# A change to a kernel

A Trainium2 kernel in Tile for eight cores. Each change is traced through the code before it is run; then its result is given, and at the end why.

## The inputs

From the reference program:

~~~python
D_MODEL = 1024
BATCH = 1
SEQ = 256
DEPTH = 1
HEAD_DIM = 64
HEADS_DIFF = 4
HEADS_MOBA = 8
N_HEADS_TOTAL = HEADS_DIFF + HEADS_MOBA
DIFF_WIDTH = HEADS_DIFF * 2 * HEAD_DIM
MOBA_WIDTH = HEADS_MOBA * HEAD_DIM
MIX_WIDTH = DIFF_WIDTH + MOBA_WIDTH
IN_PROJ_WIDTH = 3 * MIX_WIDTH
DIFF_Q_BLOCK = 128
MOBA_BLOCK = 256
MOBA_TOPK = 3
MOBA_Q_CHUNK = 16
NUM_BUCKETS = 32
MAX_DISTANCE = 2048
N_GROUPS = 4
EXPERTS_PER_GROUP = 8
N_EXPERTS = N_GROUPS * EXPERTS_PER_GROUP
EXPERTS_PER_TOKEN = 2
EXPERT_HIDDEN = 256
DISPATCH_CHUNK = 256
RMS_EPS = 1e-6
NEG_INF = -1e30
kernel_name = 'hybrid_diffattn_moba_hier_moe'
_drawn_inputs = setup_float32
def setup_float32(seed: int = 0) -> dict:
    key = jax.random.key(0)
    ks = jax.random.split(key, 20)
    f32 = jnp.float32
    def nrm(k, shape, scale):
        return jax.random.normal(k, shape, f32) * scale
    def gain(k, shape):
        return 1.0 + 0.05 * jax.random.normal(k, shape, f32)
    return {
        'x': nrm(ks[0], (BATCH, SEQ, D_MODEL), 1.0),
        'norm1_g': gain(ks[1], (DEPTH, D_MODEL)),
        'w_in': nrm(ks[2], (DEPTH, D_MODEL, IN_PROJ_WIDTH), D_MODEL ** -0.5),
        'diff_q_g': gain(ks[3], (DEPTH, HEAD_DIM)),
        'diff_k_g': gain(ks[4], (DEPTH, HEAD_DIM)),
        'lambda_q1': nrm(ks[5], (DEPTH, HEAD_DIM), 0.1),
        'lambda_k1': nrm(ks[6], (DEPTH, HEAD_DIM), 0.1),
        'lambda_q2': nrm(ks[7], (DEPTH, HEAD_DIM), 0.1),
        'lambda_k2': nrm(ks[8], (DEPTH, HEAD_DIM), 0.1),
        'diff_sub_g': gain(ks[9], (DEPTH, 2 * HEAD_DIM)),
        'moba_q_g': gain(ks[10], (DEPTH, HEAD_DIM)),
        'moba_k_g': gain(ks[11], (DEPTH, HEAD_DIM)),
        'rel_bias': nrm(ks[12], (NUM_BUCKETS, N_HEADS_TOTAL), 0.5),
        'w_out': nrm(ks[13], (DEPTH, MIX_WIDTH, D_MODEL), MIX_WIDTH ** -0.5),
        'norm2_g': gain(ks[14], (DEPTH, D_MODEL)),
        'router_group': nrm(ks[15], (DEPTH, D_MODEL, N_GROUPS), D_MODEL ** -0.5),
        'router_expert': nrm(ks[16], (DEPTH, N_GROUPS, D_MODEL, EXPERTS_PER_GROUP), D_MODEL ** -0.5),
        'w_gate': nrm(ks[17], (DEPTH, N_EXPERTS, D_MODEL, EXPERT_HIDDEN), D_MODEL ** -0.5),
        'w_up': nrm(ks[18], (DEPTH, N_EXPERTS, D_MODEL, EXPERT_HIDDEN), D_MODEL ** -0.5),
        'w_down': nrm(ks[19], (DEPTH, N_EXPERTS, EXPERT_HIDDEN, D_MODEL), EXPERT_HIDDEN ** -0.5),
    }
def setup_float32(seed=0):
    import zlib
    import numpy as np
    out = dict(_drawn_inputs(seed))
    spreads = {}
    factors = {'lambda_q1': 8.0, 'moba_q_g': 3.675, 'moba_k_g': 3.434}
    for name, (base, spread) in spreads.items():
        noise = np.random.default_rng([zlib.crc32(name.encode()), seed]).standard_normal(out[name].shape)
        drawn = base * np.exp(spread * noise) if base else spread * noise
        out[name] = __import__('jax').numpy.asarray(drawn.astype(out[name].dtype))
    for name, factor in factors.items():
        out[name] = (out[name] * factor).astype(out[name].dtype)
    return out
def setup_inputs():
    return {k: jnp.asarray(v).astype(jnp.bfloat16) for k, v in setup_float32(0).items()}
~~~

## The kernel

This version passes the check below.

~~~python
import contextlib
import math
import numpy as np
from concourse import bass, mybir
from concourse.masks import make_identity
F32 = mybir.dt.float32
F16 = mybir.dt.float16
BF16 = mybir.dt.bfloat16
ACT = mybir.ActivationFunctionType
ALU = mybir.AluOpType
AX = mybir.AxisListType
N_CORES = 8
TOK = 256
D = 1024
KT = 8
SLOTS = 32
CAP = 32
EPL = 4
EPS = 1e-6
NEG = -1e30
LAMBDA_INIT = 0.8 - 0.6 * math.exp(0.0)
ALL = ("core_a", "core_b", "hbm")
def input_shard_spec():
    return {
        "w_in": (None, None, "core_a"),
        "w_gate": (None, ALL, None, None),
        "w_up": (None, ALL, None, None),
        "w_down": (None, ALL, None, None),
    }
def _t5_bucket(n):
    n = np.maximum(n, 0)
    nf = np.maximum(n, 1).astype(np.float32)
    large = 16 + (np.log(nf / np.float32(16)) / np.float32(math.log(2048 / 16)) * np.float32(16)).astype(np.int32)
    return np.where(n < 16, n, np.minimum(large, 31))
def _bucket_onehot():
    b = np.zeros((33, 384), np.float16)
    dist = 255 - np.arange(384)
    bk = _t5_bucket(dist)
    for j in range(32):
        b[j] = (bk == j) & (dist >= 0)
    b[32] = dist < 0
    return b
P_ISD, P_NISD, P_EXPO, P_ISD8, P_NISD8, P_END = 0, 1, 2, 3, 4, 5
def _core_table():
    t = np.zeros((N_CORES, 128, P_END), np.float32)
    for c in range(N_CORES):
        isd = 1.0 if c < 4 else 0.0
        t[c, :, P_ISD] = isd
        t[c, :, P_NISD] = 1.0 - isd
        t[c, :, P_EXPO] = -0.5 * isd
        t[c, :, P_ISD8] = 0.125 * isd
        t[c, :, P_NISD8] = 0.125 * (1.0 - isd)
    return t.reshape(N_CORES * 128, P_END)
def kernel(tc, ins, outs):
    nc = tc.nc
    out = outs[0]
    group = [list(range(N_CORES))]
    x, w_in, w_out = ins["x"], ins["w_in"], ins["w_out"]
    oh33_d = nc.inline_tensor(_bucket_onehot(), name="const_oh")
    core_d = nc.inline_tensor(_core_table(), name="core_table")
    with (
        tc.sbuf_pool(name="sb", bufs=1) as sb,
        tc.psum_pool(name="pj", bufs=1) as pj,
        tc.psum_pool(name="ps", bufs=7) as ps,
        tc.manual_schedule(),
        contextlib.ExitStack() as stack,
    ):
        T2 = range(2)
        def one(name, shape=(128, 512), dt=F32):
            return ps.tile(list(shape), dt, name=name, tag="b")
        def mm(o, l, r, first, last=True):
            nc.tensor.matmul(o, l, r, start=first, stop=last, skip_group_check=True)
        idt = sb.tile([128, 128], F16, name="idt")
        blkt = sb.tile([128, 128], F16, name="blkt")
        trit = sb.tile([128, 128], F16, name="trit")
        jmt = sb.tile([128, 128], F16, name="jmt")
        iot = sb.tile([128, SLOTS], F16, name="iot")
        oh33 = sb.tile([33, 384], F16, name="oh33")
        ctab = sb.tile([128, P_END], F32, name="ctab")
        xt = sb.tile([128, 2, D], BF16, name="xt")
        win = sb.tile([128, 3, KT, 128], BF16, name="win")
        rb = sb.tile([33, 12], BF16, name="rb")
        g1 = sb.tile([128, 8], BF16, name="g1")
        g2 = sb.tile([128, 8], BF16, name="g2")
        gq4 = sb.tile([128, 4], BF16, name="gq4")
        subg = sb.tile([128, 1], BF16, name="subg")
        lamt = sb.tile([1, 4, 64], BF16, name="lamt")
        g2r = sb.tile([8, 128], BF16, name="g2r")
        g2f = sb.tile([128, 8], F32, name="g2f")
        rtE = sb.tile([128, 4, 64], BF16, name="rtE")
        rtG = sb.tile([128, 8, 4], BF16, name="rtG")
        wout = sb.tile([128, KT, 128], BF16, name="wout")
        wor = sb.tile([128, D], BF16, name="wor")
        dz = sb.tile([128, 512], BF16, name="dz")
        nc.vector.memset(dz[:], 0.0)
        extra = sb.tile([128, 2, D], BF16, name="extra")
        nc.vector.memset(extra[:], 0.0)
        identb = sb.tile([128, 128], BF16, name="identb")[:]
        lam_names = ["lambda_q1", "lambda_q2", "lambda_k1", "lambda_k2"]
        gq_names = ["diff_q_g", "diff_k_g", "moba_q_g", "moba_k_g"]
        wv = w_in[0].rearrange("(p k) (s c) -> s p k c", p=128, s=3)
        nc.sync.dma_start(out=xt[:, 0], in_=x[0, 0:128, :])
        pid_a = nc.scalar.partition_id()
        nc.sync.dma_start(out=g1[:], in_=ins["norm1_g"][0].rearrange("(p k) -> p k", k=8))
        nc.sync.dma_start(out=xt[:, 1], in_=x[0, 128:256, :])
        nc.gpsimd.memset(rb[:], NEG)
        nc.sync.dma_start(out=oh33[:], in_=oh33_d[:, :])
        nc.gpsimd.dma_start(out=rb[0:32, :], in_=ins["rel_bias"][:, :])
        make_identity(nc, identb)
        off_a = (pid_a % 4) * 128
        nc.scalar.dma_start(out=win[:, 0], in_=wv[0][:, :, bass.ds(off_a, 128)])
        nc.scalar.preload_act_table_set("natural_log_exp_and_others")
        pid_s = nc.sync.partition_id()
        off_s = (pid_s % 4) * 128
        my_cols = bass.ds(pid_s * 128, 128)
        nc.sync.dma_start(out=win[:, 1], in_=wv[1][:, :, bass.ds(off_s, 128)])
        nc.sync.dma_start(out=ctab[:], in_=core_d[my_cols, :])
        nc.sync.dma_start(out=win[:, 2], in_=wv[2][:, :, bass.ds(off_s, 128)])
        pid_v = nc.vector.partition_id()
        for i in range(4):
            nc.gpsimd.dma_start(out=gq4[:, i:i + 1], in_=bass.AP(tensor=ins[gq_names[i]], offset=0, ap=[[0, 2], [1, 64], [1, 1]]))
        for i in range(4):
            nc.gpsimd.dma_start(out=lamt[:, i], in_=ins[lam_names[i]][0:1, :])
        nc.gpsimd.dma_start(out=subg[:], in_=ins["diff_sub_g"][0].rearrange("(p o) -> p o", o=1))
        nc.gpsimd.dma_start(out=g2[:], in_=ins["norm2_g"][0].rearrange("(p k) -> p k", k=8))
        nc.gpsimd.memset(jmt[:], 0.0)
        nc.gpsimd.affine_select(out=jmt[:], in_=jmt[:], compare_op=ALU.not_equal, fill=1.0, base=-127, pattern=[[1, 128]], channel_multiplier=1)
        pid_g = nc.gpsimd.partition_id()
        ya_y = [sb.tile([128, 8, 128], F16, name=f"yall{t}") for t in T2]
        wpa = sb.tile([128, 8, 36], F16, name="wpa")
        ssa = [sb.tile([128, 8, 1], F32, name=f"ssa{t}") for t in T2]
        x1a = [sb.tile([128, 8, 128], F16, name=f"x1a{t}") for t in T2]
        ya0 = sb.tile([128, 8, 2, 64], BF16, name="ya0")
        fa0 = sb.tile([128, 2, 8, 64], BF16, name="fa0")
        ya = [sb.tile([128, 8, 64], BF16, name=f"ya1{t}") for t in T2]
        fa = [sb.tile([128, 8, 64], BF16, name=f"fa1{t}") for t in T2]
        bufs = [b[:] for b in [wout, wpa, ya0, fa0] + ssa + ya_y + x1a + ya + fa]
        cc = stack.enter_context(tc.collective(replica_groups=group, shared_outs=bufs, sems=14))
        sems = list(cc.sems)
        def gather_to(dst, src):
            s = sems.pop()
            cc.remote_dma_broadcast_einops(dst, src, remote_sem=s, repeat="R p f -> S p R f")
            return s, dst
        def scatter_to(dst, src):
            s = sems.pop()
            cc.remote_dma_broadcast_einops(dst, src, remote_sem=s, rearrange="R p S c -> S p R c")
            return s, dst
        def arrive(h):
            cc.wait_inc(h[0], 16, acquire=[h[1]])
        junkp = pj.tile([128, 512], F32, name="junkp", tag="j")
        lamp = junkp[:, 448:450]
        def warm(n, cols=448):
            for _ in range(n):
                nc.tensor.matmul(junkp[:, 0:cols], dz[:, 0:128], dz[:, 0:cols], start=True, stop=True)
        ones = sb.tile([128, 128], F16, name="ones")
        nc.vector.memset(ones[:], 1.0)
        qz = sb.tile([128, 2, TOK], F16, name="qz")
        nc.vector.memset(qz[:], 0.0)
        ve = sb.tile([128, 2, 2, 129], F16, name="ve")
        nc.vector.memset(ve[:, :, :, 128:129], 1.0)
        onef = sb.tile([1, 128], F32, name="onef")
        nc.vector.memset(onef[:], 1.0)
        eps = sb.tile([128, 1], F32, name="eps")
        nc.vector.memset(eps[:], EPS)
        eps128 = sb.tile([128, 1], F32, name="eps128")
        nc.vector.memset(eps128[:], 128 * EPS)
        nc.vector.memset(blkt[:], 0.0)
        for i in T2:
            nc.vector.memset(blkt[64 * i:64 * i + 64, 64 * i:64 * i + 64], 1.0 / 64)
        nc.vector.tensor_copy(idt[:], identb)
        ident, blk = idt[:], blkt[:]
        tri, jmat, iota = trit[:], jmt[:], iot[:]
        warm(5)
        xv = xt[:].rearrange("p t (c k) -> p t k c", k=8)
        hT = sb.tile([128, KT, TOK], F16, name="hT")
        xT = sb.tile([128, 2, KT, 128], BF16, name="xT")
        ss1 = sb.tile([128, 2], F32, name="ss1")
        junk = sb.tile([128, D], F32, name="junk")
        g1f = sb.tile([128, 8], F32, name="g1f")
        rb16 = sb.tile([33, 16], BF16, name="rb16")
        rb2 = sb.tile([33, 2], BF16, name="rb2")
        urow = sb.tile([2, 384], BF16, name="urow")
        bias = sb.tile([128, 2, 256], BF16, name="bias")
        tpd = [one(f"tpd{t}", (128, 5, 128), BF16) for t in T2]
        tpa = [one(f"tpa{t}", (128, 3, 128), BF16) for t in T2]
        def x_transposes(t):
            for k in range(5):
                nc.tensor.transpose(tpd[t][:, k], xv[:, t, k], identb)
            for k in range(3):
                nc.tensor.transpose(tpa[t][:, k], xv[:, t, 5 + k], identb)
        def x_gain(t):
            ts = slice(t * 128, (t + 1) * 128)
            nc.vector.tensor_tensor(hT[:, 0:5, ts], tpd[t][:], g1f[:, 0:5].unsqueeze(2).to_broadcast([128, 5, 128]), ALU.mult)
            for k in range(3):
                nc.scalar.activation(hT[:, 5 + k, ts], tpa[t][:, k], ACT.Copy, scale=g1f[:, 5 + k:6 + k])
        nc.scalar.activation(junk[:], xt[:, 0], ACT.Square, accum_out=ss1[:, 0:1])
        nc.vector.tensor_copy(g1f[:], g1[:])
        x_transposes(0)
        x_gain(0)
        nc.vector.tensor_copy(rb16[:, 0:8].rearrange("p (h j) -> p h j", j=2), rb[:, 0:4].unsqueeze(2).to_broadcast([33, 4, 2]))
        nc.vector.tensor_copy(rb16[:, 8:16], rb[:, 4:12])
        nc.vector.tensor_copy(rb2[:], rb16[:, bass.ds(pid_v * 2, 2)])
        x_transposes(1)
        x_gain(1)
        up = one("up", (2, 384))
        nc.tensor.matmul(up[:], rb2[:], oh33[:], start=True, stop=True)
        nc.scalar.activation(urow[:], up[:], ACT.Copy)
        junkd = sb.tile([128, D], F32, name="junkd")
        nc.vector.scalar_tensor_tensor(junkd[:], xt[:, 1], 1.0, xt[:, 1], ALU.mult, ALU.mult, accum_out=ss1[:, 1:2])
        for j in T2:
            row = urow[j:j + 1, :]
            windows = bass.AP(tensor=row.tensor, offset=row.offset, ap=[list(row.ap[0]), [1, 128], [1, 256]])
            nc.sync.dma_start(out=bias[:, j], in_=windows)
        nc.sync.dma_start(out=wor[:], in_=w_out[0, my_cols, :])
        nc.sync.dma_start(out=rtE[:].rearrange("p g (k e) -> p g k e", k=8), in_=ins["router_expert"][0].rearrange("g (p k) e -> p g k e", k=8))
        nc.sync.dma_start(out=rtG[:], in_=ins["router_group"][0].rearrange("(p k) g -> p k g", k=8))
        nc.sync.dma_start(out=g2r[:].rearrange("k (j c) -> k j c", j=2), in_=ins["norm2_g"][0].rearrange("(j k c) -> k j c", j=2, k=8))
        wgu, wd = [], []
        for e in range(EPL):
            wgu.append(sb.tile([128, KT, 2, 256], BF16, name=f"wgu{e}"))
            wd.append(sb.tile([128, 2, D], BF16, name=f"wd{e}"))
        pieces = []
        for e in range(EPL):
            for wi, nm in enumerate(("w_gate", "w_up")):
                for j in range(2):
                    src = ins[nm][0, e, j * 512:(j + 1) * 512, :].rearrange("(k c) f -> c k f", k=8)
                    pieces.append((wgu[e][64 * j:64 * j + 64, :, wi], src))
        for n in range(2):
            for e in range(EPL):
                src = ins["w_down"][0, e].rearrange("(m p) c -> p m c", p=128)
                w = 256 if (n, e) == (1, EPL - 1) else 512
                for c in range(n * 512, n * 512 + 512, w):
                    pieces.append((wd[e][:, :, c:c + w], src[:, :, c:c + w]))
        issued = []
        def load_pieces(n, after=None):
            for _ in range(n):
                o_, i_ = pieces[len(issued)]
                d = nc.sync.dma_start(out=o_, in_=i_)
                behind = [issued[-4]] if len(issued) >= 4 else []
                for b in behind + ([after] if after is not None else []):
                    tc.add_manual_dep(d.ins, b.ins.name, mybir.DependencyInfo(mybir.DependencyClass.Sync, mybir.DependencyReason.DATA), reason="pace weight loads")
                issued.append(d)
        load_pieces(9)
        vmask = sb.tile([128, 2, 128], F32, name="vmask")
        lprod = sb.tile([1, 2, 64], F32, name="lprod")
        lsum = sb.tile([1, 2], F32, name="lsum")
        lexp = sb.tile([128, 2], F32, name="lexp")
        nlam = sb.tile([128, 3], F32, name="nlam")
        lr1 = sb.tile([128, 2], F32, name="lr1")
        rs1 = sb.tile([128, 2], F32, name="rs1")
        ub = sb.tile([128, 2], BF16, name="ub")
        gm1 = sb.tile([128, 1], F32, name="gm1")
        gm2 = sb.tile([128, 1], F32, name="gm2")
        gqk = sb.tile([128, 1], F32, name="gqk")
        ygain = sb.tile([128, 1], F32, name="ygain")
        sq = sb.tile([128, 2, TOK], BF16, name="sq")
        rsq = sb.tile([128, 2, TOK], F32, name="rsq")
        kn = sb.tile([128, TOK], F16, name="kn")
        rg = sb.tile([128, KT, 36], F16, name="rg")
        nc.vector.tensor_scalar(ub[:], ss1[:], EPS / D, EPS * EPS, ALU.mult, ALU.add)
        for t in T2:
            nc.vector.tensor_copy(xT[:, t, 0:5], tpd[t][:])
        for t in T2:
            nc.vector.tensor_copy(xT[:, t, 5:8], tpa[t][:])
        qp = one("qp", (128, TOK))
        for k in range(KT):
            nc.tensor.matmul(qp[:], win[:, 0, k], hT[:, k], start=(k == 0), stop=(k == KT - 1))
        nc.scalar.activation(sq[:, 0], qp[:], ACT.Square)
        kp = one("kp", (128, TOK))
        for k in range(6):
            nc.tensor.matmul(kp[:], win[:, 1, k], hT[:, k], start=(k == 0), stop=False)
        msq = one("msq", (128, TOK))
        for t in T2:
            mm(msq[:, t * 128:(t + 1) * 128], ub[:, t:t + 1].to_broadcast([128, 128]), ident, t == 0)
        mm(msq[:], blk, sq[:, 0], False)
        for k in range(6, KT):
            nc.tensor.matmul(kp[:], win[:, 1, k], hT[:, k], start=False, stop=(k == KT - 1))
        nc.scalar.activation(rsq[:, 0], msq[:], ACT.Ln)
        nc.scalar.activation(rsq[:, 0], rsq[:, 0], ACT.Exp, scale=-0.5)
        nc.vector.tensor_tensor(gm1[:], gq4[:, 0:1], gq4[:, 1:2], ALU.mult)
        nc.vector.tensor_tensor(gm2[:], gq4[:, 2:3], gq4[:, 3:4], ALU.mult)
        nc.vector.tensor_scalar(gm1[:], gm1[:], ctab[:, P_ISD8:P_ISD8 + 1], None, ALU.mult)
        nc.vector.scalar_tensor_tensor(gqk[:], gm2[:], ctab[:, P_NISD8:P_NISD8 + 1], gm1[:], ALU.mult, ALU.add)
        msk = one("msk", (128, TOK))
        for t in T2:
            mm(msk[:, t * 128:(t + 1) * 128], ub[:, t:t + 1].to_broadcast([128, 128]), ident, t == 0)
        nc.scalar.activation(sq[:, 1], kp[:], ACT.Square)
        mm(msk[:], blk, sq[:, 1], False)
        for j in T2:
            p0 = 64 * j
            nc.vector.scalar_tensor_tensor(qz[p0:p0 + 64, j], qp[p0:p0 + 64], gqk[p0:p0 + 64], rsq[p0:p0 + 64, 0], ALU.mult, ALU.mult)
        nc.scalar.activation(rsq[:, 1], msk[:], ACT.Ln)
        nc.scalar.activation(rsq[:, 1], rsq[:, 1], ACT.Exp, scale=-0.5)
        nc.scalar.activation(lr1[:], ss1[:], ACT.Ln, bias=eps[:], scale=1.0 / D)
        nc.scalar.activation(rs1[:], lr1[:], ACT.Exp, scale=-0.5)
        nc.vector.tensor_tensor(kn[:], kp[:], rsq[:, 1], ALU.mult)
        nc.gpsimd.memset(vmask[:], 1.0)
        nc.gpsimd.tensor_copy(vmask[:, 0, 64:128], ctab[:, P_ISD:P_ISD + 1].to_broadcast([128, 64]))
        nc.gpsimd.tensor_copy(vmask[:, 1, 0:64], ctab[:, P_ISD:P_ISD + 1].to_broadcast([128, 64]))
        nc.gpsimd.tensor_tensor(lprod[:], lamt[:, 0:2], lamt[:, 2:4], ALU.mult)
        lj = sb.tile([1, 2, 64], F32, name="lj")
        for i in T2:
            nc.scalar.activation(lj[:, i], lprod[:, i], ACT.Copy, accum_out=lsum[:, i:i + 1])
        nc.gpsimd.tensor_tensor(
            rg[:, :, 0:32].rearrange("p k (g e) -> p k g e", g=4), rtE[:].rearrange("p g (k e) -> p k g e", k=8),
            g2[:].unsqueeze(2).unsqueeze(3).to_broadcast([128, 8, 4, 8]), ALU.mult)
        nc.gpsimd.tensor_tensor(rg[:, :, 32:36], rtG[:], g2[:].unsqueeze(2).to_broadcast([128, 8, 4]), ALU.mult)
        nc.gpsimd.tensor_scalar(ygain[:], subg[:], (1.0 - LAMBDA_INIT) * math.sqrt(128.0), ctab[:, P_ISD:P_ISD + 1], ALU.mult, ALU.mult)
        nc.gpsimd.tensor_tensor(ygain[:], ygain[:], ctab[:, P_NISD:P_NISD + 1], ALU.add)
        ho = sems.pop()
        for j in T2:
            cc.remote_dma_broadcast_einops(
                wout[:, :, j * 64:(j + 1) * 64], wor[:, j * 512:(j + 1) * 512].rearrange("p (s c) -> p s c", s=8),
                remote_sem=ho, rearrange="R p S c -> S p R c")
        nc.gpsimd.memset(trit[:], 1.0)
        nc.gpsimd.affine_select(out=trit[:], in_=trit[:], compare_op=ALU.is_ge, fill=0.0, base=0, pattern=[[1, 128]], channel_multiplier=-1)
        nc.gpsimd.affine_select(out=trit[:], in_=trit[:], compare_op=ALU.not_equal, fill=-512.0, base=0, pattern=[[1, 128]], channel_multiplier=-1)
        nc.gpsimd.iota(iot[:], pattern=[[1, SLOTS]], base=-512, channel_multiplier=0, allow_small_or_imprecise_dtypes=True)
        vp = [one(f"vp{t}", (128, 128)) for t in T2]
        for t in T2:
            for k in range(KT):
                mm(vp[t][:], hT[:, k, t * 128:(t + 1) * 128], win[:, 2, k], k == 0, k == KT - 1)
        S0 = one("S0", (128, 2, 128))
        S1 = one("S1", (128, 2, 256))
        mm(S0[:], jmat, bias[:, :, 128:256], True)
        mm(S1[:], jmat, bias[:], True)
        ST0 = one("ST0", (128, 2, 128))
        for j in T2:
            mm(ST0[:, j], bias[:, j, 128:256], jmat, j == 0)
        for j in T2:
            mm(S0[:, j], qz[:, j, 0:128], kn[:, 0:128], False)
        for j in T2:
            mm(S1[:, j], qz[:, j, 128:256], kn[:], False)
        nmax = sb.tile([128, 2, 2], F16, name="nmax")
        nc.vector.scalar_tensor_tensor(ve[:, :, 0, 0:128], vp[0][:].unsqueeze(1).to_broadcast([128, 2, 128]), rs1[:, 0:1], vmask[:], ALU.mult, ALU.mult)
        nc.vector.tensor_reduce(nmax[:, 0], S0[:], AX.X, ALU.max, negate=True)
        nc.vector.tensor_reduce(nmax[:, 1], S1[:], AX.X, ALU.max, negate=True)
        ST1 = one("ST1", (128, 2, 2, 128))
        for j in T2:
            mm(ST0[:, j], kn[:, 0:128], qz[:, j, 0:128], False)
        for j in T2:
            for kt in T2:
                mm(ST1[:, j, kt], bias[:, j, kt * 128:(kt + 1) * 128], jmat, j == 0 and kt == 0)
        for j in T2:
            for kt in T2:
                mm(ST1[:, j, kt], kn[:, kt * 128:(kt + 1) * 128], qz[:, j, 128:256], False)
        for j in T2:
            mm(ST0[:, j], nmax[:, 0, j:j + 1].to_broadcast([128, 128]), ident, False)
        wtp = [one(f"wtp{i}", (128, 4, 128), BF16) for i in T2]
        worT = sb.tile([128, KT, 128], BF16, name="worT")
        worv = wor[:].rearrange("p (c k) -> p k c", k=8)
        for k in range(4):
            nc.tensor.transpose(wtp[0][:, k], worv[:, k], identb)
        for j in T2:
            mm(ST1[:, j], nmax[:, 1, j:j + 1].to_broadcast([128, 128]), ident.unsqueeze(1).to_broadcast([128, 2, 128]), False)
        for k in range(4):
            nc.tensor.transpose(wtp[1][:, k], worv[:, 4 + k], identb)
        E0 = sb.tile([128, 2, 128], F16, name="E0")
        E1 = sb.tile([128, 2, 2, 128], F16, name="E1")
        nc.scalar.activation(E0[:], ST0[:], ACT.Exp)
        nc.tensor.matmul(lamp, onef[:], lsum[:], start=True, stop=True)
        nc.scalar.activation(lexp[:], lamp, ACT.Exp)
        nc.gpsimd.tensor_scalar(nlam[:, 0:1], lexp[:, 1:2], lexp[:, 0:1], -LAMBDA_INIT, ALU.subtract, ALU.add)
        nc.gpsimd.tensor_scalar(nlam[:, 1:2], nlam[:, 0:1], ctab[:, P_ISD:P_ISD + 1], ctab[:, P_NISD:P_NISD + 1], ALU.mult, ALU.add)
        nc.scalar.activation(E1[:], ST1[:], ACT.Exp)
        nc.vector.scalar_tensor_tensor(ve[:, :, 1, 0:128], vp[1][:].unsqueeze(1).to_broadcast([128, 2, 128]), rs1[:, 1:2], vmask[:], ALU.mult, ALU.mult)
        nc.vector.tensor_copy(worT[:, 0:4], wtp[0][:])
        O = [[one(f"O{t}{j}", (128, 129)) for j in T2] for t in T2]
        for j in T2:
            mm(O[0][j][:], E0[:, j], ve[:, j, 0], True)
        warm(1)
        for j in T2:
            for kt in T2:
                mm(O[1][j][:], E1[:, j, kt], ve[:, j, kt], kt == 0)
        o0 = sb.tile([128, 2, 129], F32, name="o0")
        rinv = sb.tile([128, 2, 2], F32, name="rinv")
        ratio = sb.tile([128, 2], F32, name="ratio")
        ot = sb.tile([128, 2, 128], F32, name="ot")
        oj = sb.tile([128, 2, 128], F32, name="oj")
        oss = sb.tile([128, 2], F32, name="oss")
        yn = sb.tile([128, 2, 128], F16, name="yn")
        lo = sb.tile([128, 2], F32, name="lo")
        ro = sb.tile([128, 2], F32, name="ro")
        yT = sb.tile([128, 2, 128], F16, name="yT")
        Lp = [one(f"Lp{t}", (128, 36)) for t in T2]
        yps = [one(f"yps{t}", (128, 128), F16) for t in T2]
        wpp = one("wpp", (128, 36))
        wpm = sb.tile([128, 36], F16, name="wpm")
        def sub_norm(t):
            nc.vector.reciprocal(rinv[:, t, 1:2], O[t][1][:, 128:129])
            nc.vector.scalar_tensor_tensor(ratio[:, t:t + 1], o0[:, t, 128:129], nlam[:, 1:2], rinv[:, t, 1:2], ALU.mult, ALU.mult)
            nc.vector.scalar_tensor_tensor(ot[:, t], O[t][1][:, 0:128], ratio[:, t:t + 1], o0[:, t, 0:128], ALU.mult, ALU.add)
            nc.vector.reciprocal(rinv[:, t, 0:1], o0[:, t, 128:129])
            nc.vector.scalar_tensor_tensor(oj[:, t], ot[:, t], rinv[:, t, 0:1], ot[:, t], ALU.mult, ALU.mult, accum_out=oss[:, t:t + 1])
            nc.scalar.activation(lo[:, t:t + 1], oss[:, t:t + 1], ACT.Ln, bias=eps128[:], scale=rinv[:, t, 0:1])
            nc.scalar.activation(ro[:, t:t + 1], lo[:, t:t + 1], ACT.Exp, scale=ctab[:, P_EXPO:P_EXPO + 1])
        def y_out(t):
            nc.vector.tensor_scalar(yn[:, t], ot[:, t], ro[:, t:t + 1], rinv[:, t, 0:1], ALU.mult, ALU.mult)
            nc.tensor.transpose(yps[t][:], yn[:, t], ident)
            return nc.vector.tensor_scalar(yT[:, t], yps[t][:], ygain[:], None, ALU.mult)
        nc.scalar.activation(o0[:, 0], O[0][0][:], ACT.Copy)
        nc.scalar.activation(o0[:, 1], O[1][0][:], ACT.Copy)
        nc.scalar.activation(worT[:, 4:8], wtp[1][:], ACT.Copy)
        sub_norm(0)
        sub_norm(1)
        for t in T2:
            for k in range(KT):
                mm(Lp[t][:], xT[:, t, k], rg[:, k], k == 0)
        for k in range(KT):
            nc.tensor.matmul(wpp[:], worT[:, k], rg[:, k], start=(k == 0), stop=(k == KT - 1))
        nc.vector.tensor_copy(wpm[:], wpp[:])
        warm(5)
        y_out(0)
        warm(2)
        y_done = y_out(1)
        g2p = one("g2p", (128, 8), BF16)
        nc.tensor.transpose(g2p[:], g2r[:], identb[0:8, 0:8])
        nc.scalar.activation(g2f[:], g2p[:], ACT.Copy)
        warm(3)
        load_pieces(2, y_done)
        hy = [gather_to(ya_y[0][:], yT[:, 0])]
        hw = gather_to(wpa[:], wpm[:])
        hy.append(gather_to(ya_y[1][:], yT[:, 1]))
        xs = sb.tile([128, 2, 128], BF16, name="xs")
        nc.vector.tensor_copy(xs[:].rearrange("p t (j c) -> p t j c", j=2), xt[:].rearrange("p t (j c) -> p t j c", j=2)[:, :, :, bass.ds(pid_v * 64, 64)])
        zt = [one(f"zt{t}", (128, 128)) for t in T2]
        for t in T2:
            mm(zt[t][:], identb, xs[:, t], True)
        x1s = sb.tile([128, 2, 128], F32, name="x1s")
        x1m = sb.tile([128, 2, 128], F16, name="x1m")
        ssm = sb.tile([128, 2], F32, name="ssm")
        gm = sb.tile([128, 2], F32, name="gm")
        pen = sb.tile([128, 2, 4], F32, name="pen")
        me = sb.tile([128, 2, 32], F32, name="me")
        v8 = sb.tile([128, 2, 8], F32, name="v8")
        M = sb.tile([128, 2, EPL], F16, name="M")
        L = sb.tile([128, 2, 4], F32, name="L")
        ss2 = sb.tile([128, 2], F32, name="ss2")
        lr2 = sb.tile([128, 2], F32, name="lr2")
        rs2 = sb.tile([128, 2], F32, name="rs2")
        oh = sb.tile([128, 2, EPL, SLOTS], F16, name="oh")
        ohs = sb.tile([128, 2, EPL, SLOTS], F16, name="ohs")
        pps = [one(f"pps{t}", (128, 1 + t, EPL)) for t in T2]
        hx, hs = [], []
        def z_of(t):
            for r in range(8):
                mm(zt[t][:], ya_y[t][:, r], wout[:, r], False)
        def logits_of(t):
            for r in range(8):
                mm(Lp[t][:], ya_y[t][:, r], wpa[:, r], False)
        def send(t):
            nc.scalar.activation(oj[:, t], zt[t][:], ACT.Square, accum_out=ssm[:, t:t + 1])
            hs.append(gather_to(ssa[t][:], ssm[:, t:t + 1]))
            d = nc.scalar.activation(x1m[:, t], zt[t][:], ACT.Copy)
            hx.append(gather_to(x1a[t][:], x1m[:, t]))
            nc.scalar.activation(x1s[:, t], zt[t][:], ACT.Copy)
            return d
        def r_mask(t):
            nc.vector.tensor_reduce(gm[:, t:t + 1], Lp[t][:, 32:36], AX.X, ALU.max)
            nc.vector.tensor_scalar(pen[:, t], Lp[t][:, 32:36], gm[:, t:t + 1], NEG, ALU.is_lt, ALU.mult)
            nc.vector.tensor_tensor(
                me[:, t].rearrange("p (g e) -> p g e", g=4), Lp[t][:, 0:32].rearrange("p (g e) -> p g e", g=4),
                pen[:, t].unsqueeze(2).to_broadcast([128, 4, 8]), ALU.add)
        def r_top(t):
            nc.vector.max(v8[:, t], me[:, t])
            nc.vector.tensor_scalar(M[:, t], me[:, t, bass.ds(pid_v * EPL, EPL)], v8[:, t, 1:2], None, ALU.is_ge)
        def r_rs(t):
            nc.scalar.activation(ssj[:], ssa[t][:].rearrange("p r o -> p (r o)"), ACT.Copy, accum_out=ss2[:, t:t + 1])
            nc.scalar.activation(lr2[:, t:t + 1], ss2[:, t:t + 1], ACT.Ln, bias=eps[:], scale=1.0 / D)
            nc.scalar.activation(rs2[:, t:t + 1], lr2[:, t:t + 1], ACT.Exp, scale=-0.5)
        def r_slots(t):
            nc.vector.tensor_tensor(
                oh[:, t], iota.unsqueeze(1).to_broadcast([128, EPL, SLOTS]),
                pps[t][:, 0].unsqueeze(2).to_broadcast([128, EPL, SLOTS]), ALU.is_equal)
        def r_scale(t):
            nc.vector.tensor_scalar(ohs[:, t], oh[:, t], rs2[:, t:t + 1], None, ALU.mult)
        ssj = sb.tile([128, 8], F32, name="ssj")
        cc.wait_inc(ho, 32, acquire=[wout[:]])
        arrive(hy[0])
        z_of(0)
        send(0)
        arrive(hw)
        logits_of(0)
        r_mask(0)
        r_top(0)
        arrive(hy[1])
        logits_of(1)
        r_mask(1)
        z_of(1)
        x1_done = send(1)
        r_top(1)
        load_pieces(len(pieces) - len(issued), x1_done)
        mm(pps[0][:, 0], tri, M[:, 0], True)
        warm(3)
        mm(pps[1][:, 0], ones[:], M[:, 0], True)
        mm(pps[1][:, 0], tri, M[:, 1], False)
        for t in T2:
            mm(pps[1][:, 1], ones[:], M[:, t], False)
        arrive(hs[0])
        r_rs(0)
        r_slots(0)
        r_scale(0)
        r_slots(1)
        for t in T2:
            nc.scalar.activation(L[:, t], Lp[t][:, 32:36], ACT.Copy)
        arrive(hs[1])
        r_rs(1)
        r_scale(1)
        nc.scalar.preload_act_table_set("silu_and_others")
        warm(10, 96)
        xsel = sb.tile([128, KT, EPL * SLOTS], F16, name="xsel")
        gps = [one(f"gp{j}", (128, 2, EPL * SLOTS)) for j in range(4)]
        for t in T2:
            arrive(hx[t])
            for j in range(8):
                mm(gps[j // 2][:, j % 2], x1a[t][:, j], ohs[:, t].rearrange("p e s -> p (e s)"), t == 0 and j % 2 == 0)
        for j in range(4):
            if j < 3:
                nc.vector.tensor_tensor(xsel[:, 2 * j:2 * j + 2], gps[j][:], g2f[:, 2 * j:2 * j + 2].unsqueeze(2).to_broadcast([128, 2, EPL * SLOTS]), ALU.mult)
            else:
                for i in T2:
                    nc.scalar.activation(xsel[:, 2 * j + i], gps[j][:, i], ACT.Copy, scale=g2f[:, 2 * j + i:2 * j + i + 1])
        ppsS = sb.tile([128, 2, EPL], F32, name="ppsS")
        cint = sb.tile([128, 1], mybir.dt.int32, name="cint")
        for t in T2:
            nc.scalar.activation(ppsS[:, t], pps[t][:, 0], ACT.Copy)
        nc.vector.tensor_reduce(cint[:], pps[1][:, 1], AX.X, ALU.max)
        zg = sb.tile([128, 2, 4], F32, name="zg")
        za = sb.tile([128, 2, 4], F32, name="za")
        zl = sb.tile([128, 2, EPL], F32, name="zl")
        v12 = sb.tile([128, 2], F32, name="v12")
        gsum = sb.tile([128, 2], F32, name="gsum")
        rd = sb.tile([128, 2], F32, name="rd")
        wt = sb.tile([128, 2, EPL], F16, name="wt")
        rs2b = rs2[:].unsqueeze(2).to_broadcast([128, 2, 4])
        nc.gpsimd.tensor_tensor(v12[:], v8[:, :, 0], v8[:, :, 1], ALU.add)
        nc.gpsimd.tensor_tensor(zg[:], L[:], gm[:].unsqueeze(2).to_broadcast([128, 2, 4]), ALU.subtract)
        nc.gpsimd.tensor_scalar(zl[:], me[:, :, bass.ds(pid_g * EPL, EPL)], 2.0, None, ALU.mult)
        nc.gpsimd.tensor_tensor(zl[:], zl[:], v12[:].unsqueeze(2).to_broadcast([128, 2, EPL]), ALU.subtract)
        nc.gpsimd.tensor_tensor(zg[:], zg[:], rs2b, ALU.mult)
        nc.gpsimd.tensor_tensor(zl[:], zl[:], rs2b, ALU.mult)
        nc.scalar.activation(zg[:], zg[:], ACT.Tanh, scale=0.5)
        nc.scalar.activation(zl[:], zl[:], ACT.Tanh, scale=0.5)
        nc.vector.tensor_scalar(za[:], zg[:], -1.0, 1.0, ALU.mult, ALU.add)
        nc.vector.reciprocal(za[:], za[:])
        nc.vector.scalar_tensor_tensor(zg[:], zg[:], 1.0, za[:], ALU.add, ALU.mult)
        nc.vector.tensor_reduce(gsum[:], zg[:], AX.X, ALU.add)
        nc.vector.reciprocal(rd[:], gsum[:])
        nc.vector.scalar_tensor_tensor(zl[:], zl[:], 1.0, rd[:].unsqueeze(2).to_broadcast([128, 2, EPL]), ALU.add, ALU.mult)
        nc.vector.tensor_scalar(wt[:], zl[:], 0.5, None, ALU.mult)
        ohw = sb.tile([128, 2, EPL, SLOTS], F16, name="ohw")
        cw = sb.tile([128, 2, 128], F16, name="cw")
        for t in T2:
            nc.vector.tensor_tensor(ohw[:, t], oh[:, t], wt[:, t].unsqueeze(2).to_broadcast([128, EPL, SLOTS]), ALU.mult)
        osel = sb.tile([128, D], BF16, name="osel")
        hids = []
        def up_gate(e):
            gu = one(f"gu{e}", (128, 4, SLOTS))
            for k2 in range(0, KT, 2):
                for wi in T2:
                    for m in T2:
                        for k in (k2, k2 + 1):
                            mm(gu[:, wi * 2 + m], wgu[e][:, k, wi, m * 128:(m + 1) * 128], xsel[:, k, e * SLOTS:(e + 1) * SLOTS], wi == 0 and m == 0 and k == 0)
            sg = sb.tile([128, 2, SLOTS], F32, name=f"sg{e}")
            hid = sb.tile([128, 2, SLOTS], BF16, name=f"hid{e}")
            nc.scalar.activation(sg[:], gu[:, 0:2], ACT.Silu)
            nc.vector.tensor_tensor(hid[:], gu[:, 2:4], sg[:], ALU.mult)
            hids.append(hid)
        def overflow():
            wtx = sb.tile([128, 2, EPL], F32, name="wtx")
            dg = sb.tile([128, 2, 128], F16, name="dg")
            xf = sb.tile([128, KT, TOK], F16, name="xf")
            hidT = sb.tile([128, EPL, 2, 2, 128], BF16, name="hidT")
            nc.vector.scalar_tensor_tensor(wtx[:], ppsS[:], float(CAP - 512), wt[:], ALU.is_ge, ALU.mult)
            nc.vector.scalar_tensor_tensor(wtx[:], ppsS[:], -128.0, wtx[:], ALU.is_lt, ALU.mult)
            for t in T2:
                nc.vector.tensor_scalar(dg[:, t], ident, rs2[:, t:t + 1], None, ALU.mult)
            for j in range(4):
                xp = one(f"xp{j}", (128, 2, TOK))
                for i in T2:
                    for t in T2:
                        mm(xp[:, i, t * 128:(t + 1) * 128], x1a[t][:, 2 * j + i], dg[:, t], t == 0 and i == 0)
                nc.vector.tensor_tensor(xf[:, 2 * j:2 * j + 2], xp[:], g2f[:, 2 * j:2 * j + 2].unsqueeze(2).to_broadcast([128, 2, TOK]), ALU.mult)
            for e in range(EPL):
                ht = one(f"oht{e}", (128, 2, 2, 128), BF16)
                for t in T2:
                    gu = one(f"ogu{e}{t}", (128, 2, 256))
                    for k in range(KT):
                        mm(gu[:], xf[:, k, t * 128:(t + 1) * 128], wgu[e][:, k], k == 0)
                    sg = sb.tile([128, 256], F32, name=f"osg{e}{t}")
                    hid = sb.tile([128, 256], BF16, name=f"ohid{e}{t}")
                    nc.scalar.activation(sg[:], gu[:, 0], ACT.Silu)
                    nc.vector.scalar_tensor_tensor(hid[:], gu[:, 1], wtx[:, t, e:e + 1], sg[:], ALU.mult, ALU.mult)
                    for m in T2:
                        nc.tensor.transpose(ht[:, t, m], hid[:, m * 128:(m + 1) * 128], identb)
                nc.vector.tensor_copy(hidT[:, e], ht[:])
            for t in T2:
                for n in T2:
                    dps = one(f"od{t}{n}")
                    for e in range(EPL):
                        for m in T2:
                            mm(dps[:], hidT[:, e, t, m], wd[e][:, m, n * 512:(n + 1) * 512], e == 0 and m == 0)
                    nc.vector.tensor_copy(extra[:, t, n * 512:(n + 1) * 512], dps[:])
        up_gate(0)
        up_gate(1)
        warm(4)
        count = nc.values_load(cint[0:1, 0:1], engines=[mybir.EngineType.PE, mybir.EngineType.Activation, mybir.EngineType.DVE], min_val=0, max_val=TOK)
        with tc.If(count > CAP):
            overflow()
        cwp = one("cwp", (128, 2, 128), F16)
        for t in T2:
            nc.tensor.transpose(cwp[:, t], ohw[:, t].rearrange("p e s -> p (e s)"), ident)
        nc.vector.tensor_copy(cw[:], cwp[:])
        up_gate(2)
        up_gate(3)
        ym0 = sb.tile([128, 8, 2, 64], BF16, name="ym0")
        ym1 = sb.tile([128, 2, 512], BF16, name="ym1")
        def down(dps, e, c0, w):
            p = slice(SLOTS * e, SLOTS * e + SLOTS)
            for m in T2:
                mm(dps[p], hids[e][:, m], wd[e][:, m, c0:c0 + w], m == 0, m == 1)
        def combine(name, t, c0, w):
            cps = one(name, (128, w))
            mm(cps[:], identb, extra[:, t, c0:c0 + w], True, False)
            return cps
        def add_slots(cps, t, c0, w):
            mm(cps[:], cw[:, t], osel[:, c0:c0 + w], False)
        dn0 = [one(f"dn0{h}", (128, 256)) for h in T2]
        for e in range(EPL):
            for h in T2:
                down(dn0[h], e, 256 * h, 256)
        nc.vector.tensor_copy(osel[:, 0:256], dn0[0][:])
        nc.scalar.activation(osel[:, 256:512], dn0[1][:], ACT.Copy)
        c0 = [one("c00"), combine("c10", 1, 0, 512)]
        mm(c0[0][:], cw[:, 0], osel[:, 0:512], True)
        add_slots(c0[1], 1, 0, 512)
        nc.vector.tensor_tensor(ym0[:, :, 0], c0[0][:].rearrange("p (s c) -> p s c", s=8), extra[:, 0, 0:512].rearrange("p (s c) -> p s c", s=8), ALU.add)
        nc.scalar.activation(ym0[:, :, 1], c0[1][:].rearrange("p (s c) -> p s c", s=8), ACT.Copy)
        h0 = sems.pop()
        cc.remote_dma_broadcast_einops(ya0[:], ym0[:], remote_sem=h0, rearrange="R p S t c -> S p R t c")
        dn1 = [one(f"dn1{h}", (128, 256)) for h in T2]
        for e in range(EPL):
            for h in T2:
                down(dn1[h], e, 512 + 256 * h, 256)
        nc.vector.tensor_copy(osel[:, 512:768], dn1[0][:])
        nc.scalar.activation(osel[:, 768:1024], dn1[1][:], ACT.Copy)
        c1 = [[one(f"c{t}10", (128, 256)), combine(f"c{t}11", t, 768, 256)] for t in T2]
        for t in T2:
            mm(c1[t][0][:], cw[:, t], osel[:, 512:768], True)
            add_slots(c1[t][1], t, 768, 256)
            nc.vector.tensor_tensor(ym1[:, t, 0:256], c1[t][0][:], extra[:, t, 512:768], ALU.add)
            nc.scalar.activation(ym1[:, t, 256:512], c1[t][1][:], ACT.Copy)
        ha = [scatter_to(ya[t][:], ym1[:, t].rearrange("p (s c) -> p s c", s=8)) for t in T2]
        fin0 = sb.tile([128, 2, 64], BF16, name="fin0")
        fin1 = sb.tile([128, 2, 64], BF16, name="fin1")
        fps0 = one("fps0", (128, 128))
        cc.wait_inc(h0, 16, acquire=[ya0[:]])
        for r in range(8):
            mm(fps0[:], identb, ya0[:, r].rearrange("p t c -> p (t c)"), r == 0)
        nc.vector.tensor_tensor(fin0[:], fps0[:].rearrange("p (t c) -> p t c", t=2), x1s[:, :, 0:64], ALU.add)
        h0 = sems.pop()
        cc.remote_dma_broadcast_einops(fa0[:], fin0[:], remote_sem=h0, repeat="R p t c -> S p t R c")
        warm(3)
        hf = []
        for t in T2:
            fps = one(f"fps1{t}", (128, 64))
            arrive(ha[t])
            for r in range(8):
                mm(fps[:], identb, ya[t][:, r], r == 0)
            nc.vector.tensor_tensor(fin1[:, t], fps[:], x1s[:, t, 64:128], ALU.add)
            hf.append(gather_to(fa[t][:], fin1[:, t]))
        cc.wait_inc(h0, 16, acquire=[fa0[:]])
        for t, q in ((0, nc.sync), (1, nc.scalar)):
            q.dma_start(out=out[0, t * 128:(t + 1) * 128, 0:512], in_=fa0[:, t].rearrange("p r c -> p (r c)"))
        for t, q in ((0, nc.sync), (1, nc.scalar)):
            arrive(hf[t])
            q.dma_start(out=out[0, t * 128:(t + 1) * 128, 512:1024], in_=fa[t][:].rearrange("p r c -> p (r c)"))
~~~

## The check

Each version is built for the chip and then run in the instruction-level simulator with its race detector on. The run must end, and the outputs must be finite and agree with the reference within bounds. A version can fail by a data race, a semaphore race, a deadlock, NaN or inf, wrong values, a read of memory that it has not written, or a refusal by the build. The simulator fills memory that was never written with NaN and refuses most reads of bytes that still belong to an earlier tile. Tile gives a tile its slot at its first write; tiles of one tag take their slots in the order in which the code first writes them, while other ready work may be reordered; a deadlock over slots is found when the kernel is built. The race detector takes semaphore waits and drains, with what follows from them, as order. Queue order serves between TensorE's matmuls and transposes, except in the row-tile case below; on another engine it does not order a compute instruction's write after an earlier compute instruction's read, whatever the distance. It also counts as data races, when nothing orders them, two engines on one PSUM bank and 32-partition quadrant, reads included; two matmuls from different row tiles of one tiling mode into one bank and quadrant; and two Pool instructions in which different Q7 cores both read or both write the same 16 partitions, the cores being counted from each operand's start partition. A wait on an engine's compute instruction covers its earlier compute instructions. Most reads of SBUF or PSUM bytes last written under another tensor's name are refused, padding included.

## Change 1, to the kernel above

~~~diff
--- before.py
+++ after.py
@@ -14,7 +14,7 @@
 D = 1024
 KT = 8
 SLOTS = 32
-CAP = 32
+CAP = 8
 EPL = 4
 EPS = 1e-6
 NEG = -1e30
@@ -316,6 +316,7 @@
         nc.gpsimd.affine_select(out=trit[:], in_=trit[:], compare_op=ALU.is_ge, fill=0.0, base=0, pattern=[[1, 128]], channel_multiplier=-1)
         nc.gpsimd.affine_select(out=trit[:], in_=trit[:], compare_op=ALU.not_equal, fill=-512.0, base=0, pattern=[[1, 128]], channel_multiplier=-1)
         nc.gpsimd.iota(iot[:], pattern=[[1, SLOTS]], base=-512, channel_multiplier=0, allow_small_or_imprecise_dtypes=True)
+        nc.gpsimd.memset(iot[:, CAP:SLOTS], -30000.0)
         vp = [one(f"vp{t}", (128, 128)) for t in T2]
         for t in T2:
             for k in range(KT):
@@ -507,7 +508,7 @@
         r_rs(1)
         r_scale(1)
         nc.scalar.preload_act_table_set("silu_and_others")
-        warm(10, 96)
+        warm(2)
         xsel = sb.tile([128, KT, EPL * SLOTS], F16, name="xsel")
         gps = [one(f"gp{j}", (128, 2, EPL * SLOTS)) for j in range(4)]
         for t in T2:
@@ -553,24 +554,27 @@
         for t in T2:
             nc.vector.tensor_tensor(ohw[:, t], oh[:, t], wt[:, t].unsqueeze(2).to_broadcast([128, EPL, SLOTS]), ALU.mult)
         osel = sb.tile([128, D], BF16, name="osel")
-        hids = []
-        def up_gate(e):
-            gu = one(f"gu{e}", (128, 4, SLOTS))
-            for k2 in range(0, KT, 2):
-                for wi in T2:
-                    for m in T2:
-                        for k in (k2, k2 + 1):
-                            mm(gu[:, wi * 2 + m], wgu[e][:, k, wi, m * 128:(m + 1) * 128], xsel[:, k, e * SLOTS:(e + 1) * SLOTS], wi == 0 and m == 0 and k == 0)
-            sg = sb.tile([128, 2, SLOTS], F32, name=f"sg{e}")
-            hid = sb.tile([128, 2, SLOTS], BF16, name=f"hid{e}")
-            nc.scalar.activation(sg[:], gu[:, 0:2], ACT.Silu)
-            nc.vector.tensor_tensor(hid[:], gu[:, 2:4], sg[:], ALU.mult)
-            hids.append(hid)
+        gu = one("gu", (128, 2, 256))
+        sg = sb.tile([128, 256], F32, name="sg")
+        hid = sb.tile([128, 256], BF16, name="hid")
+        hidT = sb.tile([128, 2, 128], BF16, name="hidT")
+        def up_gate(k, e, wi, nw):
+            p = slice(SLOTS * e, SLOTS * e + SLOTS)
+            mm(gu[p, wi:wi + nw], xsel[:, k, p], wgu[e][:, k, wi:wi + nw], k == 0 and wi == 0)
+        def silu(p):
+            nc.scalar.activation(sg[p], gu[p, 0], ACT.Silu)
+        def hidden(p):
+            nc.vector.tensor_tensor(hid[p], gu[p, 1], sg[p], ALU.mult)
+        def transpose(p):
+            ht = one(f"ht{p.start}", (128, 2, p.stop - p.start), BF16)
+            for m in T2:
+                nc.tensor.transpose(ht[:, m], hid[p, m * 128:(m + 1) * 128], identb[p, p])
+            nc.vector.tensor_copy(hidT[:, :, p], ht[:])
         def overflow():
             wtx = sb.tile([128, 2, EPL], F32, name="wtx")
             dg = sb.tile([128, 2, 128], F16, name="dg")
             xf = sb.tile([128, KT, TOK], F16, name="xf")
-            hidT = sb.tile([128, EPL, 2, 2, 128], BF16, name="hidT")
+            hidX = sb.tile([128, EPL, 2, 2, 128], BF16, name="hidX")
             nc.vector.scalar_tensor_tensor(wtx[:], ppsS[:], float(CAP - 512), wt[:], ALU.is_ge, ALU.mult)
             nc.vector.scalar_tensor_tensor(wtx[:], ppsS[:], -128.0, wtx[:], ALU.is_lt, ALU.mult)
             for t in T2:
@@ -584,41 +588,50 @@
             for e in range(EPL):
                 ht = one(f"oht{e}", (128, 2, 2, 128), BF16)
                 for t in T2:
-                    gu = one(f"ogu{e}{t}", (128, 2, 256))
+                    og = one(f"ogu{e}{t}", (128, 2, 256))
                     for k in range(KT):
-                        mm(gu[:], xf[:, k, t * 128:(t + 1) * 128], wgu[e][:, k], k == 0)
-                    sg = sb.tile([128, 256], F32, name=f"osg{e}{t}")
-                    hid = sb.tile([128, 256], BF16, name=f"ohid{e}{t}")
-                    nc.scalar.activation(sg[:], gu[:, 0], ACT.Silu)
-                    nc.vector.scalar_tensor_tensor(hid[:], gu[:, 1], wtx[:, t, e:e + 1], sg[:], ALU.mult, ALU.mult)
+                        mm(og[:], xf[:, k, t * 128:(t + 1) * 128], wgu[e][:, k], k == 0)
+                    osg = sb.tile([128, 256], F32, name=f"osg{e}{t}")
+                    ohid = sb.tile([128, 256], BF16, name=f"ohid{e}{t}")
+                    nc.scalar.activation(osg[:], og[:, 0], ACT.Silu)
+                    nc.vector.scalar_tensor_tensor(ohid[:], og[:, 1], wtx[:, t, e:e + 1], osg[:], ALU.mult, ALU.mult)
                     for m in T2:
-                        nc.tensor.transpose(ht[:, t, m], hid[:, m * 128:(m + 1) * 128], identb)
-                nc.vector.tensor_copy(hidT[:, e], ht[:])
+                        nc.tensor.transpose(ht[:, t, m], ohid[:, m * 128:(m + 1) * 128], identb)
+                nc.vector.tensor_copy(hidX[:, e], ht[:])
             for t in T2:
                 for n in T2:
                     dps = one(f"od{t}{n}")
                     for e in range(EPL):
                         for m in T2:
-                            mm(dps[:], hidT[:, e, t, m], wd[e][:, m, n * 512:(n + 1) * 512], e == 0 and m == 0)
+                            mm(dps[:], hidX[:, e, t, m], wd[e][:, m, n * 512:(n + 1) * 512], e == 0 and m == 0)
                     nc.vector.tensor_copy(extra[:, t, n * 512:(n + 1) * 512], dps[:])
-        up_gate(0)
-        up_gate(1)
-        warm(4)
+        most, last = slice(0, 3 * SLOTS), slice(3 * SLOTS, 4 * SLOTS)
+        for k in range(KT):
+            for e in range(3):
+                up_gate(k, e, 0, 2)
+        silu(most)
+        hidden(most)
+        for k in range(KT):
+            up_gate(k, 3, 0, 1)
+        silu(last)
         count = nc.values_load(cint[0:1, 0:1], engines=[mybir.EngineType.PE, mybir.EngineType.Activation, mybir.EngineType.DVE], min_val=0, max_val=TOK)
         with tc.If(count > CAP):
             overflow()
+        transpose(most)
         cwp = one("cwp", (128, 2, 128), F16)
         for t in T2:
             nc.tensor.transpose(cwp[:, t], ohw[:, t].rearrange("p e s -> p (e s)"), ident)
         nc.vector.tensor_copy(cw[:], cwp[:])
-        up_gate(2)
-        up_gate(3)
+        for k in range(KT):
+            up_gate(k, 3, 1, 1)
+        hidden(last)
+        transpose(last)
         ym0 = sb.tile([128, 8, 2, 64], BF16, name="ym0")
         ym1 = sb.tile([128, 2, 512], BF16, name="ym1")
         def down(dps, e, c0, w):
             p = slice(SLOTS * e, SLOTS * e + SLOTS)
             for m in T2:
-                mm(dps[p], hids[e][:, m], wd[e][:, m, c0:c0 + w], m == 0, m == 1)
+                mm(dps[p], hidT[:, m, p], wd[e][:, m, c0:c0 + w], m == 0, m == 1)
         def combine(name, t, c0, w):
             cps = one(name, (128, w))
             mm(cps[:], identb, extra[:, t, c0:c0 + w], True, False)
~~~

### Trace

1. The diff, hunk by hunk.
 - `CAP` goes 32 to 8, while `SLOTS` stays 32. It feeds `wtx` and `tc.If(count > CAP)`.
 - A Pool memset on `iot[:, 8:32]` follows the iota.
 - `warm(10, 96)` becomes `warm(2)`, on `junkp` columns 0:448.
 - `hids`, the per-expert `gu{e}`, `sg{e}` and `hid{e}` are removed. One `gu` bank (tag "b"), one `sg`, `hid` and `hidT`, and the helpers `up_gate`, `silu`, `hidden` and `transpose` are added.
 - In `overflow`, `hidT` becomes `hidX`, and the locals become `og`, `osg` and `ohid`.
 - The call order around the If changes, `warm(4)` goes, and `down` reads `hidT[:, m, p]`.

2. `CAP`. `trit` holds 1 above the diagonal and -512 on it, so a chosen token gets `pps` = pos - 512 and an unchosen one gets at least 0. `iot` holds -512..-481, exact in fp16, and then -30000 in columns 8..31 (1875 × 16, also exact). Is some token matched twice or not at all? Pos 0..7 gives -512..-505 and matches column pos. Pos 8 gives -504, which matches nothing, since column 8 now holds -30000. In `overflow`, `ppsS >= 8 - 512` admits -504 and above, and `ppsS < -128` drops unchosen tokens; the largest chosen value is -257. Slots and overflow therefore partition the chosen tokens.

3. Empty slots. `oh` is 0 in columns 8..31, so `ohs`, `gps` and `xsel` are finite zeros there, `hid` is 0, and `cw` has zero rows. No unwritten byte enters, because the tiles are still written at full width.

4. The memset on Pool. Its neighbour is the iota on the same 128 partitions, a write after a write. Both operands start at partition 0, so core k owns 16k..16k+15 in each, and no core meets another's partitions. The overlap is tracked in the tile's access history, and the DVE reads in `r_slots` depend on both writes.

5. The overflow branch. 256 tokens × 2 over 32 experts average 16 each, so `count > 8` will hold on essentially every core. The branch must be right.
 - `xp[:, i, t*128:...]`: one start, at t=0, i=0. The remaining columns find clear bits and overwrite. 2×256 fp32 is exactly one bank.
 - `og`: lhsT is `xf[:, k, 128 tokens]` and rhs is [128, 2, 256], so 512 columns, one bank.
 - `ht` is 2×2×128 bf16, 1024 bytes. `hidX[:, e]` takes its full shape, and `od` contracts `hidX[:, e, t, m]` with `wd[e][:, m]` over e and m, starting once.
 - `extra` is then rewritten over both t and both n, and later reads add it once per column range: c00 and c{t}10 by DVE, c10 and c{t}11 by matmul.
 All engines used are PE, ACT and DVE, the three that load `count`. Only Silu is used on ACT, with its set preloaded.

6. PSUM slots across the If. Does `gu`, held from before the If until `hidden(last)`, starve seven slots? Inside, at most an `oht` and `og` pair, or a few of `xp`/`od`, are live, and each is released by its reader in code order. First writes follow code order: gu, then xp0..3, then per expert ogu, oht, ogu, then od, then ht0, cwp, ht96, dn00. The pps, Lp and gps readers stand before. No tile waits for a later one.

7. `up_gate(k, e, 0, 2)`. The output is `gu[32e:32e+32, 0:2]`: 32 partitions, 512 fp32, one bank. lhsT `xsel[:, k, p]` is [128, 32]; rhs `wgu[e][:, k, 0:2]` is [128, 2, 256]. Starts come at k=0 for e=0, 1, 2 in one bank. Would e=1's start erase e=0's bits before k=1? The Trainium skill's page "PSUM — Partial Sum Buffer" states that a first matmul clears the bank only on the quadrants it writes, and that groups in different quadrants are independent. Trip k=1, e=0 therefore adds, and k=7 ends the sum.

8. Expert 3 in halves. `up_gate(0, 3, 0, 1)` starts and clears quadrant 3 over the whole bank, then sets columns 0..255. After the If, `up_gate(0, 3, 1, 1)` has start False. Are columns 256..511 stale-set? No matmul wrote those columns of quadrant 3 of this bank between, since `gu` keeps the slot, so the bits are clear and k=0 overwrites; k=1..7 add.

9. Collisions on `gu`. `silu(most)` (ACT) and `hidden(most)` (DVE) read quadrants 0..2; PE's next matmuls write only quadrant 3. `silu(last)` reads quadrant 3 before PE's second half writes it: same tensor, same bank, two engines, so Tile serializes that pair. `hidden` reads `sg`, so it follows `silu`. DVE takes one PSUM and one SBUF input, starting at the same quadrant.

10. `transpose(most)`: `hid[0:96, m*128:...]` against `identb[0:96, 0:96]` gives `ht[:, m]` as [128, 96], bf16 to bf16. The 2-byte pair rule: 96 is even and `ht[:, 1]` starts at byte 192, so every pair is an aligned word. For `last`, the width is 32 and the second run starts at byte 64.

11. `transpose(last)` contracts over partitions 96..127. Is that legal, and does it race? `identb[96:128, 96:128]` is a diagonal block, hence an identity, and both operands start at 96. The Trainium skill's page "TensorE: Matmul & The Clock Gate" allows row starts 0/32/64/96. Both m trips use that one row tile, into the bank of `ht96`, which no other matmul touches while it lives; the slot's former occupant is released after its reader. That closes the row-tile question.

12. `down`. `hidT[i, m, slot]` holds hidden unit m*128+i, and `wd[e]` is laid out `(m p) c -> p m c`, so indices agree. Columns 0:96 and 96:128 of `hidT` are both copied before the first `down`. e=0 reads 0:32, e=3 reads 96:128. Nothing else reads `hids`.

13. The rest. `warm(2)` stays below column 448, where `lamp` sits. SBUF growth is 2048 - 1536 = 512 bytes, small. No semaphore or remote send changes. More tokens pass through bf16 `extra`, ahead of a bf16 result.

14. Weighing. No fault is found. The riskiest new access is the split accumulation of expert 3 in `gu`, closed by `k == 0 and wi == 0` clearing the whole bank on quadrant 3. Residual risk lies in the row-96 transpose at build and in the overflow branch, now taken. A pass is expected.

Verdict before the run: it passes the check (chance of passing: 83 in 100).

### Result

The version deadlocked.

~~~text
concourse.bass_interp.DeadlockException: Deadlock detected!
Tile xp0_758 (needed by I-749, BassTileConditionalBlock from kernel.py::618) is waiting for a slot of tag 'b' of pool 'ps' (bufs=7); only 1 of that tag's slots is held (by gu_698), but this control-flow block can't start until as many are free as its body uses.
If the tiles on a line above must be live at the same time, raise bufs= for their tag or give some of them another tag.
Core 0, ins I-951, InstMatmult from kernel.py::571 deadlocked waiting for instruction I-941, InstMatmult from kernel.py::72 to start in instruction I-951
Core 0, ins I-951, InstMatmult from kernel.py::571 deadlocked waiting for instruction I-749, BassTileConditionalBlock from kernel.py::618 to start in instruction I-951
Core 0, ins I-952, InstMatmult from kernel.py::571 deadlocked waiting for instruction I-941, InstMatmult from kernel.py::72 to start in instruction I-952
Core 0, ins I-952, InstMatmult from kernel.py::571 deadlocked waiting for instruction I-951, InstMatmult from kernel.py::571 to start in instruction I-952
Core 0, ins I-953, InstTensorCopy from kernel.py::572 deadlocked waiting for instruction I-951, InstMatmult from kernel.py::571 to complete in instruction I-953
Core 0, ins I-953, InstTensorCopy from kernel.py::572 deadlocked waiting for instruction I-952, InstMatmult from kernel.py::571 to complete in instruction I-953
Core 0, ins I-953, InstTensorCopy from kernel.py::572 deadlocked waiting for instruction I-941, InstMatmult from kernel.py::72 to start in instruction I-953
Core 0, ins I-953, InstTensorCopy from kernel.py::572 deadlocked waiting for instruction I-749, BassTileConditionalBlock from kernel.py::618 to start in instruction I-953
Core 0, ins I-955, InstMatmult from kernel.py::623 deadlocked waiting for instruction I-951, InstMatmult from kernel.py::571 to start in instruction I-955
Core 0, ins I-955, InstMatmult from kernel.py::623 deadlocked waiting for instruction I-952, InstMatmult from /opt
~~~

## Trying a fix

The message is about slots. Tile xp0_758, the first tag 'b' tile of the conditional block I-749, waits for a slot of tag 'b' of pool 'ps' (bufs=7), and the only slot held is gu_698's; the block starts only when as many slots are free as its body uses. One held slot blocks it, so the body needs all seven: overflow() first writes 4 xp, 4 oht, 8 ogu and 4 od tiles. The added line `gu = one("gu", (128, 2, 256))` is written before the If, but its last reader, `hidden(last)`, stands after it. The block waits for gu, and gu's release waits behind the block; I-951 to I-955 only follow. The message is cut at I-955. Step 6 counted live tiles inside the arm instead of this entry demand. A repair can keep gu's bank out of tag 'b' across the If. All eight banks are taken, but `junkp` is idle between `warm(2)` and the last `warm(3)`, so gu can be a view of it, and the split of expert 3 stays.

~~~diff
--- before.py
+++ after.py
@@ -555,5 +555,5 @@
             nc.vector.tensor_tensor(ohw[:, t], oh[:, t], wt[:, t].unsqueeze(2).to_broadcast([128, EPL, SLOTS]), ALU.mult)
         osel = sb.tile([128, D], BF16, name="osel")
-        gu = one("gu", (128, 2, 256))
+        gu = junkp[:].rearrange("p (w c) -> p w c", w=2)
         sg = sb.tile([128, 256], F32, name="sg")
         hid = sb.tile([128, 256], BF16, name="hid")
~~~

No tag 'b' tile then crosses the If, and all seven slots can become free; `junkp` already lived across it under tag "j". Its 512 fp32 columns fit gu exactly, `lamp` has been read long before, and each expert's start clears the bits the warm matmuls left in its quadrant. The last `warm(3)` waits for gu's readers. Remaining risks are the quadrant-wise starts, the transpose at row 96 and the overflow arm, now taken. A pass is more likely than not. Chance of passing: 82 in 100.

The patched version passed the check.

The run confirms that `gu` in the bank of `junkp` clears the deadlock, and it bears out the quadrant-wise starts and the row-96 transpose for the check; the patched version was not run on a chip. The patch cures the fault and keeps the split of expert 3. It gives up a bank of `gu`'s own: no `warm` may stand where `gu` holds sums that are still to be read, and the final `warm(3)` now waits for `gu`'s readers. The code shows no other place to mend.

## Why change 1 failed

The deciding rule is the message's: the block "can't start until as many are free as its body uses". Its demand of seven is bounded from both sides. With one slot held, six are not enough; and the passing kernel built a body with the same twenty tiles from seven slots.

Before the change nothing of tag "b" was held there: `gu0` and `gu1` had their last readers before the If, and `gu2` and `gu3` were first written after it.

On a chip. The build stops while the instructions are being ordered, so no program exists and nothing reaches a chip.

The trace in hindsight. Step 6 asked the right question, "Does `gu`, held from before the If until `hidden(last)`, starve seven slots?", and closed it wrongly. It reckoned as if slots were taken one by one between ordinary instructions. A conditional block is scheduled as one unit, so its whole slot demand must be free when it starts, with `gu` outside it.

The claim "No tile waits for a later one" was asserted. Noting that `overflow()` takes more tiles than `bufs=7`, so that it can ask for every slot, and that `gu`'s second half is written after the If, would have shown the risk.

Step 5's point that the branch is taken on essentially every core is beside the failure, which does not depend on `count`. The access ranked riskiest in step 14, the split accumulation in `gu`, was not the fault: the patched version keeps it and passes.

To carry over. When a change keeps a PSUM tile that the body does not use alive across a `tc.If`, take the body's slot demand for that tag, which can be all of `bufs` once the body has at least that many tiles, and add the slots held by such tiles, whose last reader stands after the block. Compare the sum with `bufs`, not the momentary live set inside the body.
